# A change to a kernel

A Trainium2 kernel in raw Bass. Each change is traced through the code before it is run; then its result is given, and at the end why.

## The inputs

From the reference program:

~~~python
D_MODEL = 2048
BATCH = 1
SEQ = 128
DEPTH = 1
DEC_BATCH = 1
DEC_SEQ = 256
PAST_LEN = 128
GRID_W = 64
D_MIX = D_MODEL
GLA_WIDTH = D_MIX // 2
GLA_HEADS = 4
GLA_DV = GLA_WIDTH // GLA_HEADS
GLA_DK = GLA_DV // 2
GLA_KDIM = GLA_HEADS * GLA_DK
GLA_RANK = 16
GLA_TAU = 16.0
GLA_CHUNK = 64
HY_WIDTH = D_MIX - GLA_WIDTH
HY_ORDER = 2
HY_SHORT = 3
HY_BANDS = 16
HY_PE_DIM = 1 + 2 * HY_BANDS
HY_FILTER_HIDDEN = 64
HY_TARGET = 1e-2
HY_FAST_PCT = 0.3
HY_SLOW_PCT = 1.5
N_GROUPS = 4
EXP_PER_GROUP = 4
N_EXPERTS = N_GROUPS * EXP_PER_GROUP
TOP_K_IN_GROUP = 2
D_EXPERT = D_MODEL // 4
N_IN_COLS = 2 * GLA_KDIM + 2 * GLA_WIDTH + 2 * GLA_RANK + (HY_ORDER + 1) * HY_WIDTH
EPS = 1e-6
kernel_name = 'hybrid_gla_hyena_hmoe_diffusion_step'
~~~

The reference program's inputs, by name, type and shape:

~~~text
x_prompt: float32 [1, 128, 2048]
x_sample: float32 [1, 256, 2048]
c: float32 [1, 2048]
state_gla_fwd: float32 [1, 1, 4, 128, 256]
state_gla_bwd: float32 [1, 1, 4, 128, 256]
c_ctx: float32 [2048]
w_ada: float32 [1, 2048, 12288]
b_ada: float32 [1, 12288]
g_pre_mix: float32 [1, 2048]
g_post_mix: float32 [1, 2048]
g_pre_ffn: float32 [1, 2048]
g_post_ffn: float32 [1, 2048]
w_in: float32 [1, 2048, 6176]
w_dec_f: float32 [1, 16, 512]
b_dec_f: float32 [1, 512]
w_dec_b: float32 [1, 16, 512]
b_dec_b: float32 [1, 512]
g_gla: float32 [1, 256]
hy_conv_w: float32 [1, 3, 3072]
hy_conv_b: float32 [1, 3072]
hy_w1: float32 [1, 33, 64]
hy_b1: float32 [1, 64]
hy_w2: float32 [1, 64, 64]
hy_b2: float32 [1, 64]
hy_w3: float32 [1, 64, 4096]
hy_freq: float32 [1, 64]
hy_bias: float32 [1, 2, 1024]
g_hy: float32 [1, 1024]
w_out: float32 [1, 2048, 2048]
w_router_grp: float32 [1, 2048, 4]
b_router_grp: float32 [1, 4]
w_router_exp: float32 [1, 2048, 16]
b_router_exp: float32 [1, 16]
w_exp_gate: float32 [1, 16, 2048, 512]
w_exp_up: float32 [1, 16, 2048, 512]
w_exp_down: float32 [1, 16, 512, 2048]
~~~

## The kernel

This version passes the check below. Parts that the changes do not touch are left out, as marked.

~~~python
import math
from contextlib import ExitStack
import numpy as np
import concourse.bass as bass
from concourse import mybir
F32 = mybir.dt.float32
I32 = mybir.dt.int32
ALU = mybir.AluOpType
ACT = mybir.ActivationFunctionType
AX = mybir.AxisListType
P = 128
D = 2048
KT = D // P
SEQ, DEC = 128, 256
NT = (SEQ + DEC) // P
TOK = NT * P
COND = [0, 1, 1]
HEADS, DK, DV, CHUNK = 4, 128, 256, 64
NCH = TOK // CHUNK
# ... lines 20 to 23 left out
BANDS, HID = 16, 64
PE_DIM = 1 + 2 * BANDS
NG, EPG = 4, 4
NE = NG * EPG
DE = 512
EPS = 1e-6
NCOL = 512
COL_Q, COL_K, COL_V, COL_G = 0, 512, 1024, 2048
COL_LR, COL_HY = 3072, 3104
SLOT = 4096
RING = 3
BLK = 64
# ... lines 36 to 41 stand in the diff
PI_SAFE = 3.1415925
TILES = [[0], [1, 2]]
NROW = 6
COS, SIN, COS_ODD, SIN_ODD, BACK = 0, 1, 2, 3, 4
NTAB = 10
def shape_constants():
    ident = np.eye(P, dtype=np.float32)
    tri = np.triu(np.ones((P, P), np.float32), 1)
    sel = np.zeros((P, 2, P), np.float32)
    for j in range(4):
        for c in range(2):
            sel[32 * j + c, c] = 1
    total = np.zeros((P, 32), np.float32)
    for j in range(4):
        total[32 * j + np.arange(NG + NE), np.arange(NG + NE)] = 1
# ... lines 57 to 64 stand in the diff
    masks[:, 0] = same & (i[:, None] <= i[None, :])
    masks[:, 1] = same & (i[:, None] >= i[None, :])
    w = (i + 0.5) * np.pi / P
    even, odd = np.outer(i, w), np.outer(i + 0.5, w)
    ahead = [np.cos(even), np.sin(even), np.cos(odd), np.sin(odd)]
    back = [m.T / n for m, n in zip(ahead[:2] + ahead, (P, P, 2 * P, 2 * P, 2 * P, 2 * P))]
    dft = np.stack(ahead + back, 1)
    pe, decay = np.zeros((PE_DIM, TOK), np.float32), np.zeros((P, NT, HYW), np.float32)
    bands = np.linspace(1e-4, BANDS - 1, BANDS, dtype=np.float32).astype(np.float64)
    rate = np.abs(np.linspace(math.log(1e-2) / 1.5, math.log(1e-2) / 0.3, HYW, dtype=np.float32))
    for tiles in TILES:
        n = P * len(tiles)
        for a, t in enumerate(tiles):
            taps = (len(tiles) * i + a).astype(np.float64)
            ang = (2 * np.pi * taps / n)[:, None] * bands
            t01 = taps / (n - 1)
            pe[:, t * P:(t + 1) * P] = np.concatenate([t01[:, None], np.cos(ang), -np.sin(ang)], 1).T
            decay[:, t] = np.exp(-t01[:, None] * rate.astype(np.float64))
    return dict(k_base=base, k_masks=masks, k_dft=dft.astype(np.float32).reshape(P, -1), k_pe=pe, k_decay=decay)
N_ROWS = BLK + MAXB + 2 + TOK // BLK + MAXB + 1
class Engine:
    def __init__(self, eng, step_sem):
        self.e, self.step, self.n, self.last = eng, step_sem, {}, None
    def op(self, ins, sem=None):
        sem = self.step if sem is None else sem
        ins.then_inc(sem, 1)
        self.n[sem.name] = self.n.get(sem.name, 0) + 1
        self.last = (sem, self.n[sem.name])
    def sync(self):
        self.e.wait_ge(*self.last)
# ... lines 95 to 99 left out
AT_GAIN = AT_MOD + 6 * NCOL
# ... lines 101 to 103 left out
def build(nc, T):
    ctx = ExitStack()
    with ctx:
        def sb(name, shape, dt=F32):
            return ctx.enter_context(nc.sbuf_tensor("s_" + name, shape, dt))
        sems = {}
        def S(name):
            if name not in sems:
                sems[name] = ctx.enter_context(nc.semaphore(name))
            return sems[name]
        mem = sb("mem", [P, MEM])
        ring_mem = mem[:, 0:AT_ARENA]
        arena = mem[:, AT_ARENA:AT_HT]
# ... lines 117 to 123 stand in the diff
        attm = sb("attm", [P, 2, 2, P])
        sT = sb("sT", [P, KT, 32])
        modT = sb("modT", [P, 2, 2, KT])
        colA = sb("colA", [P, 50])
        colB = sb("colB", [P, 96])
        hdn = sb("hdn", [P, TOK])
        stat = sb("stat", [P, 64])
        decs = sb("decs", [P, 2, HEADS, NCH])
        one_col = sb("one_col", [P, 2, 32])
        slot_i = sb("slot_i", [P, 2, NT], I32)
        wpair = sb("wpair", [P, 2, NT])
# ... lines 135 to 140 stand in the diff
        sel = base[:, 2 * P:4 * P].rearrange("p (c m) -> p c m", c=2)
        total = base[:, 4 * P:4 * P + 32]
        at_row = 4 * P + 32
        pos_row = base[:, at_row:at_row + BLK]
        blk_row = base[:, at_row + BLK:at_row + BLK + MAXB + 2]
# ... lines 146 to 151 stand in the diff
            assert start + n <= ARENA, (start, n)
            v = arena[0:rows, start:start + n]
            if len(shape) == 1:
                return v
            names = "abcde"[:len(shape)]
            sizes = dict(zip(names, shape))
# ... lines 158 to 161 left out
        w1s = region(24576, HID, rows=PE_DIM)
        w2s = region(24640, 2 * HID, rows=HID)
        pe_sb = region(24768, TOK, rows=PE_DIM)
        ftmp = region(23552, 2, TOK)
        rowsA = region(25856, P, rows=50)
        rowsB = region(25984, P, rows=96)
# ... lines 168 to 193 left out
        def at(start, *shape, rows=P):
            v = mem[0:rows, start:start + int(np.prod(shape))]
# ... lines 196 to 198 left out
        br = mem[:, AT_GAIN + 512:AT_GAIN + 512 + NG + NE]
        rt_at = [AT_GAIN + 544]
        rT = region(23040, TOK)
        def small(*shape):
            v = at(rt_at[0], *shape)
            rt_at[0] += int(np.prod(shape))
            assert rt_at[0] <= MEM
            return v
        r_log, r_ex, r_grp = small(NT, NG + NE), small(2, NT, 4), small(NT, 4)
        r_t4, r_pri, r_oh = small(NT, 4), small(NT, 4), small(2, NT, 4)
        r_top, r_t1, r_pg, r_m2 = small(NT), small(NT), small(NT), small(NT)
        r_one, r_pair, r_slot = small(2, NT, NE), small(NT, NE), small(NT, NE)
# ... lines 211 to 216 stand in the diff
        def weights(e, j):
            i = (LOADS_A_EXPERT * e + j) % len(MOE_SLOTS)
            return mem[:, MOE_SLOTS[i]:MOE_SLOTS[i] + SLOT].rearrange("p (k n) -> p k n", k=8 if j < 4 else 2)
        hgT = at(43008, KT, BLK)
        heT = at(43008 + KT * BLK, 4, BLK)
        hg = at(AT_MOD, D, rows=BLK)
        he = at(AT_MOD + D, DE, rows=BLK)
        sg = at(AT_GAIN + 512, DE, rows=BLK)
        ysl = at(AT_GAIN + 1024, 2, NCOL)
        yga_at = [MOE_SLOTS[i] + o for i in (6, 7, 8) for o in (0, D)]
# ... lines 227 to 232 stand in the diff
        uses, used = {}, {b: [] for b in range(8)}
        def nth_read(reader, key):
            names = used[uses[key][0]]
            return sum(reader in uses[k][1] for k in names[:uses[key][2]])
        def wait_read(eng, reader, key):
            eng.wait_ge(S(f"free_{reader}{uses[key][0]}"), nth_read(reader, key))
        def take(pe, bank, key, readers=("dve",)):
            assert key not in uses, key
            if used[bank]:
                for r in uses[used[bank][-1]][1]:
                    wait_read(pe, r, used[bank][-1])
            uses[key] = (bank, readers, len(used[bank]) + 1)
            used[bank].append(key)
        def filled(key):
            return S(f"full{uses[key][0]}")
        def read(eng, key):
            bank, _, nth = uses[key]
            eng.wait_ge(S(f"full{bank}"), nth)
            return bank
        def freed(reader, key):
            return S(f"free_{reader}{uses[key][0]}")
# ... lines 254 to 256 left out
        def next_slot(pe, src):
            i = len(loads)
            slot = i % RING if i < KT else (i - KT + 1) % 2
            nth = 1 + sum(n == slot for n, _ in loads)
# ... lines 261 to 263 left out
        def slot_done(ins, key=None):
            if key is None:
                n = 1 + sum(s is S("ring_used") for s, _ in released)
                ins.then_inc(S("ring_used"), 1)
                released.append((S("ring_used"), n))
            else:
                ins.then_inc(filled(key), 1)
                released.append((filled(key), uses[key][2]))
# ... lines 272 to 280 left out
        CHUNKS, PIECES = 16, 4
# ... lines 282 to 289 left out
        def piece_src(n):
            q, a, b = chunk_place(n // PIECES)
            rows = n % PIECES * 4 * P
# ... lines 293 to 303 left out
        def wait_chunk_summed(eng, m):
            if m in CLOSING:
                bank, _, nth = uses[chunk_key(m)]
# ... lines 307 to 316 left out
        def _(pe):
            mm, tr = nc.tensor.matmul, nc.tensor.transpose
# ... lines 319 to 321 left out
            tr(ps[:, 5, 0:50], rowsA, ident[0:50, 0:50]).then_inc(filled("colA"), 1)
            pe.wait_ge(S("in_rowsB"), 32)
            take(pe, 4, "colB")
            tr(ps[:, 4, 0:96], rowsB, ident[0:96, 0:96]).then_inc(filled("colB"), 1)
            pe.wait_ge(S("in_mlp"), 16 * 9)
            take(pe, 3, "hid1")
            mm(ps[0:HID, 3, 0:TOK], w1s, pe_sb, start=True, stop=True).then_inc(filled("hid1"), 1)
            def ada_sum(m):
# ... lines 330 to 340 left out
                mi.then_inc(filled(key) if m in CLOSING else S("chunk_summed"), 1)
            ada_at = [0]
            def ada_step():
# ... lines 344 to 346 left out
                for n in range(8):
# ... lines 348 to 353 left out
                    if k == KT - 1 and n == 3:
                        m.then_inc(filled(key), 1)
                slot_done(m, key if k == KT - 1 else None)
            def x_turn(kt):
# ... lines 358 to 360 left out
                m.then_inc(filled(f"xT{kt}"), 1)
            pe.wait_ge(S("sT_ready"), 2)
            for k in range(KT):
                ada_step()
                if k == KT - 8:
                    pe.wait_ge(S("hid_ready"), 1)
                    take(pe, 3, "hid2")
                    mm(ps[:, 3, 0:TOK], w2s, ftmp[0:HID, 1, :], start=True, stop=True).then_inc(filled("hid2"), 1)
# ... lines 369 to 372 left out
            def mod_columns(q, bank):
# ... lines 374 to 376 left out
                m.then_inc(filled(f"modT{q}"), 1)
# ... lines 378 to 381 left out
            def project_half(key, kind, w, col0, kh, readers=("act",), between=None, banks=(0, 1, 2, 3)):
                n = 4 if kind == "fm" else NT
                v = next_slot(pe, w_block(w, kh * 8 * P, col0))
                for m_ in range(n):
# ... lines 386 to 400 left out
                    if kh == 1 and m_ < n - 1:
                        m.then_inc(filled(bk), 1)
# ... lines 403 to 415 left out
            m.then_inc(filled("lr"), 1)
            wait_read(pe, "act", "lr")
            pe.wait_ge(S("in_dec"), 128)
            for d in range(2):
                for h in range(HEADS):
                    take(pe, 4 + h % 2, f"la{d}{h}", ("act", "dve"))
                    mm(ps[:, 4 + h % 2, 0:TOK], wdec[:, d, h * DK:(h + 1) * DK], lrT,
                       start=True, stop=True).then_inc(filled(f"la{d}{h}"), 1)
# ... lines 424 to 426 left out
            for d in range(2):
                pe.wait_ge(S("ks_ready"), d + 1)
                for t in range(NT):
# ... lines 430 to 432 left out
                    m.then_inc(filled(f"ks{d}{t}"), 1)
            project("g0", "tm", w_in, COL_G)
            project("g1", "tm", w_in, COL_G + NCOL)
            def gla_updates(h):
                wait_read(pe, "act", "ks12")
                wait_read(pe, "act", "v1_2")
                for i in range(5):
                    for d in range(2):
# ... lines 441 to 445 left out
                        m.then_inc(filled(f"upd{h}{i}{d}"), 1)
            def gla_scores(h, t):
# ... lines 448 to 451 left out
                m.then_inc(filled(f"att{h}{t}"), 1)
            def gla_output(h, t):
# ... lines 454 to 467 left out
                m.then_inc(filled(f"o{h}{t}"), 1)
# ... lines 469 to 475 left out
            def hy_turn(hb, part):
                wait_read(pe, "dve", f"hy{hb}{part}_3")
                for t in range(NT):
# ... lines 479 to 483 left out
                    m.then_inc(filled(key), 1)
            def transform(src, table, key, bank, readers):
                take(pe, bank, key, readers)
                mm(ps[:, bank, :], dft[:, table, :], src, start=True, stop=True).then_inc(filled(key), 1)
            def filter_taps(ho):
# ... lines 489 to 491 left out
                for t in range(NT):
                    for d in range(2):
                        half, key = slice(HID * d, HID * (d + 1)), f"f{ho}{t}{d}"
                        take(pe, (7, 4, 5, 6, 7, 4)[2 * t + d], key)
                        mm(ps[:, uses[key][0], :], hdn[half, t * P:(t + 1) * P], w3[half, :], start=True,
                           stop=True).then_inc(filled(key), 1)
            def filter_norms(ho):
                pe.wait_ge(S("absf_ready"), NT * (ho + 1))
                for s, tiles in enumerate(TILES):
# ... lines 501 to 503 left out
                    m.then_inc(filled(f"norm{ho}{s}"), 1)
# ... lines 505 to 520 left out
            def conv_back(ho):
                for t in range(NT):
# ... lines 523 to 527 left out
                    m.then_inc(filled(f"c{ho}{t}"), 1)
# ... lines 529 to 544 left out
            def turn_y(g, banks):
                pe.wait_ge(*((S("ygla_ready"), NT * HEADS), (S("yhy_ready"), NT))[g])
                for kt in range(8):
# ... lines 548 to 554 left out
                    m.then_inc(filled(f"yT{g}{kt}"), 1)
# ... lines 556 to 574 left out
            for t in range(NT):
                pe.wait_ge(S("x2_scaled"), t + 1)
                for g in range(4):
# ... lines 578 to 582 left out
                    m.then_inc(filled(key), 1)
# ... lines 584 to 587 left out
            for k in range(KT):
                j = k % 4
                m = mm(ps[32 * j:32 * j + 32, 5, 0:TOK], wr[:, k, :], hT[:, k, :], start=(k < 4), stop=(k >= KT - 4),
                       skip_group_check=True)
            m.then_inc(filled("routerT"), 1)
            def turn_back(t):
                for g in range(4):
                    key, bank = f"h2{t}{g}", (0, 1, 2, 4)[g]
                    take(pe, bank, key, ("act",))
                    for i in range(4):
                        m = tr(ps[:, bank, i * P:(i + 1) * P], hT[:, 4 * g + i, t * P:(t + 1) * P], ident)
                    m.then_inc(filled(key), 1)
            turn_back(0)
            wait_read(pe, "act", "routerT")
            take(pe, 6, "router")
            for t in range(NT):
                m = mm(ps[:, 6, t * 32:t * 32 + 32], rT[:, t * P:(t + 1) * P], total, start=True, stop=True,
                       skip_group_check=True)
            m.then_inc(filled("router"), 1)
# ... lines 607 to 609 left out
            take(pe, 3, "rank")
            for t in range(NT):
                for s in range(t + 1):
                    mm(ps[:, 3, t * NE:(t + 1) * NE], tri if s == t else ones[:, :], r_pair[:, s, :], start=(s == 0),
                       stop=(s == t), skip_group_check=True)
            for s in range(NT):
                m = mm(ps[:, 3, NT * NE:(NT + 1) * NE], ones[:, :], r_pair[:, s, :], start=(s == 0),
                       stop=(s == NT - 1), skip_group_check=True)
            m.then_inc(filled("rank"), 1)
            def turn_rows():
                for i in range(2):
                    for q in range(8):
                        k = 8 * i + q
                        m = tr(ps[:, 2 + i, q * BLK:(q + 1) * BLK], hg[:, k:D:KT], ident[0:BLK, 0:BLK])
                    m.then_inc(S("x_turns"), 1)
            pe.wait_ge(S("slots_ready"), 1)
            take(pe, 7, "index")
            mm(ps[0:BLK, 7, 0:MAXB + 1], ones[:, 0:BLK], none_row, start=True, stop=False)
# ... lines 628 to 633 stand in the diff
            for j in range(LOADS_A_EXPERT):
                pe.sem_inc(S(f"used{j}"), 1)
            pe.sem_inc(S("x_turns"), 1)
            pe.wait_ge(S("x_gathered"), 16)
            turn_rows()
            def weights_in(e, j):
                i = LOADS_A_EXPERT * e + j
                pe.wait_ge(S(f"w{i % len(MOE_SLOTS)}"), 16 * (i // len(MOE_SLOTS) + 1))
            def expert_block(e, b):
                pe.wait_ge(S("he_ready"), b + 1)
                pe.wait_ge(S("x_turned"), b * 2 + 2)
                for kh in range(2):
                    for which in range(2):
                        weights_in(e, 2 * kh + which)
                    for k in range(8):
                        for which in range(2):
                            half = slice(BLK * which, BLK * (which + 1))
                            m = mm(ps[half, 0, :], hgT[:, kh * 8 + k, :], weights(e, 2 * kh + which)[:, k, :],
                                   start=(kh + k == 0), stop=(kh * 8 + k == KT - 1), skip_group_check=True)
                            if k == 7:
                                m.then_inc(S(f"used{2 * kh + which}"), 1)
                pe.wait_ge(S("x_gathered"), b * 16 + 32)
                pe.nop(nofuse=True)
                turn_rows()
                pe.wait_ge(S("he_ready"), b + 2)
                pe.nop(nofuse=True)
                for q in range(4):
                    m = tr(ps[:, 1, q * BLK:(q + 1) * BLK], he[:, q:DE:4], ident[0:BLK, 0:BLK])
                m.then_inc(S("he_turns"), 1)
                pe.wait_ge(S("he_turned"), b + 2)
                pe.wait_ge(S("y_read_act"), b + 1)
                pe.wait_ge(S("y_read_dve"), b + 1)
# ... lines 666 to 674 stand in the diff
            first = 0
            for e in range(NE):
                end = pe.value_load(tab_i[0:1, e:e + 1], min_val=1, max_val=MAXB)
                with pe.Fori(first, end) as b:
                    expert_block(e, b)
                first = end
            pe.wait_ge(S("y_read_act"), nblk + 1)
            pe.wait_ge(S("y_read_dve"), nblk + 1)
            pe.nop(nofuse=True)
            for c in range(2):
                for j in range(4):
                    key = f"gate1{j}{c}"
                    take(pe, 4 * c + j, key)
                    mm(ps[:, 4 * c + j, :], sel[32 * j:32 * j + 2, c, :], mod[32 * j:32 * j + 2, 5, :],
                       start=True, stop=True).then_inc(filled(key), 1)
        @block.sync
        def _(sp):
            sp.dma_start(rowsA[0:16, :], T["c_ctx"].rearrange("(k p) -> k p", p=P)).then_inc(S("in_rowsA"), 16)
            sp.dma_start(rowsA[16:32, :], T["c"][0].rearrange("(k p) -> k p", p=P)).then_inc(S("in_rowsA"), 16)
            sp.dma_start(rowsA[32:40, :], T["g_hy"][0].rearrange("(k p) -> k p", p=P)).then_inc(S("in_rowsA"), 16)
            sp.dma_start(rowsA[40:42, :], T["g_gla"][0].rearrange("(k p) -> k p", p=P)).then_inc(S("in_rowsA"), 16)
            sp.dma_start(rowsA[42:46, :], T["b_dec_f"][0].rearrange("(k p) -> k p", p=P)).then_inc(S("in_rowsA"), 16)
            sp.dma_start(rowsA[46:50, :], T["b_dec_b"][0].rearrange("(k p) -> k p", p=P)).then_inc(S("in_rowsA"), 16)
            sp.dma_start(base[:, :], T["k_base"]).then_inc(S("in_base"), 16)
# ... lines 699 to 740 left out
            sp.wait_ge(filled("router"), uses["router"][2])
# ... lines 742 to 761 left out
        def _(pool):
# ... lines 763 to 767 left out
            g.op(nc.gpsimd.memset(ones[:, :], 1.0))
# ... lines 769 to 777 left out
            bias = T["b_ada"][0].rearrange("(q j n) -> j q n", j=4, n=NCOL)
            for c in range(2):
                pool.dma_start(mod[c:P:32, :, :], bias).then_inc(S("in_rows"), 16)
            for i, name in enumerate(("g_pre_mix", "g_post_mix", "g_pre_ffn", "g_post_ffn")):
                for c in range(2):
                    pool.dma_start(gain[c:P:32, i, :], T[name].rearrange("a (j n) -> (a j) n", j=4)
# ... lines 784 to 787 left out
            for j in range(4):
                r = 32 * j
                pool.dma_start(wdec[r:r + RANK, 0, :], T["w_dec_f"][0]).then_inc(S("in_dec"), 16)
                pool.dma_start(wdec[r + RANK:r + 2 * RANK, 1, :], T["w_dec_b"][0]).then_inc(S("in_dec"), 16)
            pool.dma_start(masks[:, :, :], T["k_masks"]).then_inc(S("in_masks"), 16)
            w3v = T["hy_w3"][0].rearrange("h (d o c) -> h d o c", d=2, o=2)
# ... lines 794 to 799 left out
            for h in range(HEADS):
                if h == 0:
                    pool.wait_ge(S("ks_ready"), 2)
                else:
                    wait_read(pool, "dve", f"o{h - 1}2")
                for d, name in enumerate(("state_gla_fwd", "state_gla_bwd")):
                    pool.dma_start(Sst[:, d, 2, :], T[name][0, 0, h]).then_inc(S("in_s0"), 16)
# ... lines 807 to 815 stand in the diff
            pool.dma_start(dft, T["k_dft"].rearrange("p (i m) -> p i m", m=P)).then_inc(S("in_dft"), 16)
            for hb in range(2):
                for o in range(2):
                    ho = 2 * hb + o
                    cols = slice(hb * HALF, (hb + 1) * HALF)
                    if ho > 0:
                        pool.wait_ge(S("taps_read"), ho)
                        load_w3(hb, o)
                        if ho == 2:
                            pool.dma_start(decay, T["k_decay"][:, :, cols]).then_inc(S("in_decay"), 16)
                        pool.wait_ge(S("G_done"), ho)
                    pool.dma_start(biasr, T["hy_bias"][0, o:o + 1, cols].broadcast_to([P, HALF])).then_inc(S("in_bias"), 16)
# ... lines 828 to 842 left out
            wrg, wre = T["w_router_grp"][0], T["w_router_exp"][0]
            pool.dma_start(wr[:, :, 0:NG], wrg.rearrange("(k p) n -> p k n", p=P)).then_inc(S("in_router"), 16)
            pool.dma_start(wr[:, :, NG:NG + NE], wre.rearrange("(k p) n -> p k n", p=P)).then_inc(S("in_router"), 16)
            pool.dma_start(br[:, 0:NG], T["b_router_grp"].broadcast_to([P, NG])).then_inc(S("in_router"), 16)
            pool.dma_start(br[:, NG:NG + NE], T["b_router_exp"].broadcast_to([P, NE])).then_inc(S("in_router"), 16)
            pool.wait_ge(S("h_stored"), 16 * NT)
            pool.wait_ge(S("tables_ready"), 1)
            wait_read(pool, "dve", "index")
            nblk = pool.value_load(tab_i[0:1, NE - 1:NE], min_val=NE, max_val=MAXB)
            last = pool.value_load(tab_i[0:1, NE - 2:NE - 1], min_val=1, max_val=MAXB - 1)
            def fetch(b):
                pool.wait_ge(S("x_turns"), b * 2 + 1)
                pool.nop(nofuse=True)
                nc.gpsimd.tensor_copy(idx_now[:, :], idx_i[:, bass.ds(b, 1)]).then_inc(S("idx_in"), 1)
                pool.wait_ge(S("idx_in"), b + 1)
                pool.nop(nofuse=True)
                pool.indirect_dma_start(out=hg, out_offset=None, in_=h_dram,
                                        in_offset=bass.IndirectOffsetOnAxis(ap=idx_now[:, :], axis=0),
                                        bounds_check=TOK - 1, oob_is_err=False).then_inc(S("x_gathered"), 16)
            def gather_y(index, tiles):
                for t in tiles:
                    for r in range(2):
                        i = r * NT + t
                        pool.indirect_dma_start(out=yga[t][r], out_offset=None, in_=y_dram,
# ... lines 867 to 887 stand in the diff
        @block.scalar
        def _(act):
            a = Engine(act, S("act_step"))
            A = nc.scalar.activation
            def load(dst, src, sem):
                act.dma_start(dst, src).then_inc(S(sem), 16)
            load(rowsB[0:72, :], T["hy_conv_w"][0].rearrange("j (m p) -> (j m) p", p=P), "in_rowsB")
            load(rowsB[72:96, :], T["hy_conv_b"][0].rearrange("(m p) -> m p", p=P), "in_rowsB")
            b2, freq = T["hy_b2"].rearrange("a h -> h a"), T["hy_freq"].rearrange("a h -> h a")
            for dst, src in ((w1s, T["hy_w1"][0]), (w2s[:, 0:HID], T["hy_w2"][0]), (w2s[:, HID:2 * HID], T["hy_w2"][0]),
                             (pe_sb, T["k_pe"]), (fcol[0:HID, 0:1], T["hy_b1"].rearrange("a h -> h a")),
# ... lines 899 to 923 left out
            def h_columns(name):
                for kt in range(KT):
                    b = read(act, f"{name}{kt}")
# ... lines 927 to 970 left out
            for hb, part, ho in HYENA_BLOCKS:
# ... lines 972 to 976 left out
                for m_ in range(4):
                    key, c = f"hy{hb}{part}_{m_}", part * 8 + hb * 4 + m_
                    b = read(act, key)
                    a.op(A(hyT[:, m_, :], ps[:, b, 0:TOK], ACT.Identity, bias=colB[:, 72 + c:73 + c],
                           scale=colB[:, 24 + c:25 + c]), freed("act", key))
# ... lines 982 to 998 left out
            def y_columns(g):
                for kt in range(8):
                    key = f"yT{g}{kt}"
                    b = read(act, key)
                    c = 40 + kt % 2 if g == 0 else 32 + kt
                    a.op(A(hT[:, 8 * g + kt, :], ps[:, b, 0:TOK], ACT.Copy, scale=colA[:, c:c + 1]), freed("act", key))
# ... lines 1005 to 1010 left out
            def h_columns2(t):
                for g in (0, 2):
                    b = read(act, f"h2T{t}{g}")
                    for i in range(4):
                        kt = 4 * g + i
                        a.op(A(hT[:, kt, t * P:(t + 1) * P], ps[:, b, i * P:(i + 1) * P], ACT.Identity,
                               bias=modT[:, 0, COND[t], kt:kt + 1], scale=modT[:, 1, COND[t], kt:kt + 1]),
                             freed("act", f"h2T{t}{g}") if i == 3 else None)
# ... lines 1019 to 1026 stand in the diff
            for nb in range(4):
                for t in range(NT):
                    key = f"wo{nb}_{t}"
                    b = read(act, key)
# ... lines 1031 to 1036 stand in the diff
                    if nb == 3:
                        norm_tile(t)
            h_columns2(1)
            h_columns2(2)
            b = read(act, "routerT")
            a.op(A(rT, ps[:, b, 0:TOK], ACT.Copy), freed("act", "routerT"))
            def h_rows(t):
                for g in range(4):
                    b = read(act, f"h2{t}{g}")
                    a.op(A(h_tm[:, t, g * NCOL:(g + 1) * NCOL], ps[:, b, :], ACT.Copy), freed("act", f"h2{t}{g}"))
# ... lines 1047 to 1049 left out
            h_rows(1)
            h_rows(2)
            def turned(value):
                for i in range(2):
                    act.wait_ge(S("x_turns"), value + i)
                    A(hgT[:, 8 * i:8 * i + 8, :].rearrange("p k s -> p (k s)"), ps[:, 2 + i, :],
# ... lines 1056 to 1064 stand in the diff
                act.wait_ge(S("he_ready"), b + 1)
# ... lines 1066 to 1078 stand in the diff
            weigh(0)
            for t in range(NT):
                if t + 1 < NT:
                    weigh(t + 1)
                act.wait_ge(S("y_added"), t + 1)
                squares(yga[t][0], y_sb[:, 0, :], 32 + t)
# ... lines 1085 to 1087 left out
        def _(dve):
# ... lines 1089 to 1091 left out
            def inverse_roots(col, n):
                rms_n[0] += 1
                dve.wait_ge(S("rms"), rms_n[0])
                v.op(ve.reciprocal(stat[:, col:col + n], stat[:, col:col + n]))
                v.sync()
            v.op(ve.memset(stat[:, 62:63], EPS), S("eps_ready"))
            b = read(dve, "colA")
            v.op(ve.tensor_copy(colA[:, :], ps[:, b, 0:50]), freed("dve", "colA"))
            b = read(dve, "colB")
            v.op(ve.tensor_copy(colB[:, :], ps[:, b, 0:96]), freed("dve", "colB"))
            def sine_argument(key, bcol, n_rows):
                b = read(dve, key)
                u, n = ftmp[0:n_rows, 0, :], ftmp[0:n_rows, 1, :]
                v.op(ve.tensor_scalar(u, ps[0:n_rows, b, 0:TOK], fcol[0:n_rows, bcol:bcol + 1], fcol[0:n_rows, 2:3],
                                      ALU.add, ALU.mult),
                     freed("dve", key))
# ... lines 1108 to 1140 left out
            def ada_pieces(m, which):
# ... lines 1142 to 1144 left out
                for i in which:
                    n = PIECES * m + i
                    dve.wait_ge(S(f"piece{n % 2}"), 32 * (n // 2 + 1))
                    for k in range(4):
                        for c in range(2):
# ... lines 1150 to 1152 left out
                            else:
                                if c == 0:
                                    v.sync()
                                last = (k == 3 and c == 1)
# ... lines 1157 to 1159 left out
                if which[-1] == PIECES - 1:
                    dve.sem_inc(S("chunk_ready"), 1)
# ... lines 1162 to 1191 left out
            LAST = (CHUNK - 1, 0)
            chunks = lambda x: x.rearrange("p h (c s) -> p (h c) s", s=CHUNK)
            for d in range(2):
# ... lines 1195 to 1201 left out
                last = chunks(Bb[d])[:, :, LAST[d]:LAST[d] + 1].to_broadcast([P, HEADS * NCH, CHUNK])
# ... lines 1203 to 1219 left out
            def state_updates(h):
                for i in range(5):
# ... lines 1222 to 1225 left out
                    for d in range(2):
                        c, old, new = SCAN[d][i]
                        key = f"upd{h}{i}{d}"
                        upd, sem = ps[:, read(dve, key), 0:DV], freed("dve", key)
# ... lines 1230 to 1272 left out
            def filter_sums(ho, meanwhile):
# ... lines 1274 to 1280 left out
                dve.sem_inc(S("taps_read"), 1)
# ... lines 1282 to 1287 left out
                dve.wait_ge(filled(f"norm{ho}1"), uses[f"norm{ho}1"][2])
# ... lines 1289 to 1388 left out
            def h_columns2(t):
                for g in (1, 3):
                    b = read(dve, f"h2T{t}{g}")
                    for i in range(4):
                        kt = 4 * g + i
                        v.op(ve.tensor_scalar(hT[:, kt, t * P:(t + 1) * P], ps[:, b, i * P:(i + 1) * P],
                                              modT[:, 1, COND[t], kt:kt + 1], modT[:, 0, COND[t], kt:kt + 1],
                                              ALU.mult, ALU.add), freed("dve", f"h2T{t}{g}") if i == 3 else None)
# ... lines 1397 to 1413 left out
            for nb in range(4):
# ... lines 1415 to 1422 left out
                for t in range(NT):
                    b = read(dve, f"wo{nb}_{t}")
                    v.op(ve.tensor_tensor(y_sb[:, t, js], y_sb[:, t, js], ps[:, b, :], ALU.mult), freed("dve", f"wo{nb}_{t}"))
                    if nb == 3:
                        v.sync()
                        norm_tile(t)
            h_columns2(1)
            h_columns2(2)
            for i in range(4):
                v.op(ve.memset(r_pri[:, :, i:i + 1], float(4 - i)))
            b = read(dve, "router")
            lg = ps[:, b, 0:NT * 32].rearrange("p (t e) -> p t e", e=32)[:, :, 0:NG + NE]
            dve.wait_ge(S("in_router"), 64)
            def step(ins, sem=None):
                v.op(ins, sem)
                v.sync()
            def over(x, n):
                return x.unsqueeze(2).to_broadcast([P, NT, n])
            step(ve.tensor_tensor(r_log, lg, br.unsqueeze(1).to_broadcast([P, NT, NG + NE]), ALU.add), freed("dve", "router"))
            def first_largest(x, out, top):
                step(ve.tensor_reduce(top, x, AX.X, ALU.max))
                step(ve.tensor_tensor(r_t4, x, over(top, 4), ALU.is_equal))
                step(ve.tensor_tensor(r_t4, r_t4, r_pri, ALU.mult))
                step(ve.tensor_reduce(r_t1, r_t4, AX.X, ALU.max))
                step(ve.tensor_tensor(out, r_t4, over(r_t1, 4), ALU.is_equal))
            glog, elog = r_log[:, :, 0:NG], r_log[:, :, NG:NG + NE]
            first_largest(glog, r_grp, r_top)
            step(ve.tensor_tensor(r_ex[:, 0], glog, over(r_top, 4), ALU.subtract))
# ... lines 1451 to 1455 left out
            step(ve.tensor_reduce(r_ex[:, 1].rearrange("p t e -> p (t e)"), r_sel.rearrange("p t (e g) -> p (t e) g", g=NG),
                                  AX.X, ALU.add))
            step(ve.tensor_reduce(r_top, r_ex[:, 1], AX.X, ALU.max))
            step(ve.tensor_tensor(r_ex[:, 1], r_ex[:, 1], over(r_top, 4), ALU.subtract), S("exp_arg"))
            dve.wait_ge(S("exp_done"), 1)
            step(ve.tensor_reduce(r_pg, r_ex[:, 0], AX.X, ALU.add))
            step(ve.reciprocal(r_pg, r_pg))
            first_largest(r_ex[:, 1], r_oh[:, 0], r_top)
# ... lines 1464 to 1480 stand in the diff
                                  over_row.unsqueeze(1).to_broadcast([P, NE, TOK // BLK]), ALU.is_gt))
            step(ve.tensor_reduce(r_nb, r_cmp, AX.X, ALU.add))
            step(ve.tensor_tensor_scan(r_end, ones[:, 0:NE], r_nb, 0.0, ALU.mult, ALU.add))
            step(ve.tensor_tensor(r_first, r_end, r_nb, ALU.subtract))
            rank = ps[:, b, 0:NT * NE].rearrange("p (t e) -> p t e", e=NE)
            step(ve.scalar_tensor_tensor(out=r_slot, in0=r_first.unsqueeze(1).to_broadcast([P, NT, NE]), scalar=float(BLK),
                                         in1=rank, op0=ALU.mult, op1=ALU.add), freed("dve", "rank"))
# ... lines 1488 to 1490 left out
            step(ve.tensor_reduce(r_sl, r_one.rearrange("p r t e -> p (r t) e"), AX.X, ALU.add))
# ... lines 1492 to 1495 left out
            v.op(ve.tensor_tensor(r_blk, r_step[:, :, 0:MAXB + 1], r_step[:, :, 1:MAXB + 2], ALU.subtract))
            step(ve.scalar_tensor_tensor(out=r_pos, in0=r_n, scalar=-float(BLK), in1=r_sl, op0=ALU.mult, op1=ALU.add))
            for i in range(2 * NT):
                v.op(ve.tensor_scalar(r_tok[:, i, :], pos_row, r_pos[:, i:i + 1], tok_less[:, i % NT:i % NT + 1],
                                      ALU.is_equal, ALU.mult), S("slots_ready") if i == 2 * NT - 1 else None)
# ... lines 1501 to 1507 stand in the diff
            step(ve.tensor_tensor(r_pos, r_sl, r_n, ALU.add))
            v.op(ve.tensor_copy(early_i[:, :], r_pos))
            step(ve.tensor_tensor(r_n, r_sl, r_n, ALU.subtract))
            step(ve.tensor_scalar(r_n, r_n, float(NO_ROW), None, ALU.add))
            step(ve.tensor_copy(late_i[:, :], r_n), S("slots_split"))
            dve.wait_ge(S("tables_ready"), 1)
            nblk = dve.value_load(tab_i[0:1, NE - 1:NE], min_val=NE, max_val=MAXB)
            for name in ("he_ready", "he_turned", "y_read_dve"):
                dve.sem_inc(S(name), 1)
            with dve.Fori(0, nblk) as b:
                dve.wait_ge(S("used3"), b + 2)
                dve.wait_ge(S("sg_ready"), b + 1)
                ve.tensor_tensor(he, sg, ps[0:BLK, 0, :], ALU.mult).then_inc(S("he_ready"), 1)
# ... lines 1521 to 1529 stand in the diff
                y0, y1 = yga[t]
                dve.wait_ge(S(f"y_gathered{t}1"), 32 if t == 0 else 16)
                v.op(ve.scalar_tensor_tensor(out=y0, in0=y1, scalar=wpair[:, 1, t:t + 1], in1=y0, op0=ALU.mult,
                                             op1=ALU.add), S("y_added"))
                v.sync()
                if t < 2:
                    for j in range(4):
                        read(dve, f"gate1{j}{t}")
# ... lines 1538 to 1548 left out
_INS = ["x_prompt", "x_sample", "c", "state_gla_fwd", "state_gla_bwd", "c_ctx", "w_ada", "b_ada", "g_pre_mix",
# ... lines 1550 to 1552 left out
_OUTS = [("y_prompt", (1, SEQ, D)), ("y_sample", (1, DEC, D)), ("new_fwd", (1, 1, HEADS, DK, DV)),
         ("new_bwd", (1, 1, HEADS, DK, DV))]
def kernel(**inputs):
# ... lines 1556 to 1558 left out
    arrays = {name: np.ascontiguousarray(inputs[name]) for name in _INS}
    arrays.update(shape_constants())
    T = {name: nc.dram_tensor("in_" + name, a.shape, mybir.dt.from_np(a.dtype), kind="ExternalInput").ap()
         for name, a in arrays.items()}
    for name, shape in _OUTS:
        T[name] = nc.dram_tensor("out_" + name, shape, F32, kind="ExternalOutput").ap()
    build(nc, T)
    r = run_bass_kernel_spmd(nc, [{"in_" + name: a for name, a in arrays.items()}], core_ids=[0])
    return tuple(r.results[0]["out_" + name] for name, _ in _OUTS)
~~~

## The check

Each version is built for the chip and then run in the instruction-level simulator with its race detector on. The run must end, and the outputs must be finite and agree with the reference within bounds. A version can fail by a data race, a semaphore race, a deadlock, NaN or inf, wrong values, a read of memory that it has not written, or a refusal by the build. The simulator fills memory that was never written with NaN and refuses most reads of bytes that still belong to an earlier tile.

## Change 1, to the kernel above

~~~diff
--- before.py
+++ after.py
@@ -36,6 +36,7 @@
 MAXB = NE + (2 * TOK - 2) // BLK
 Y_ROWS = NE * BLK + 3 * DEC
 NO_ROW = 4096
+FILLS = Y_ROWS // DEC
 MAGIC = 1.5 * 2.0 ** 23
 TWO_PI_HI = 6.28125
 TWO_PI_LO = 2 * math.pi - TWO_PI_HI
@@ -57,8 +58,11 @@
     rows = np.concatenate([np.arange(BLK) - BLK, BLK * np.arange(MAXB + 2), BLK * np.arange(TOK // BLK) + 0.5,
                            np.full(MAXB + 1, TOK / P)])
     rows[BLK + MAXB + 2] = -0.5
+    i_half = np.arange(P)[:, None]
     tokens = np.arange(P)[:, None] + P * np.arange(NT)[None, :] - TOK
-    base = np.concatenate([ident, tri, sel.reshape(P, 2 * P), total, np.tile(rows, (P, 1)), tokens], 1).astype(np.float32)
+    store = 2 * (i_half % BLK + BLK * np.arange(MAXB)[None, :]) + i_half // BLK
+    base = np.concatenate([ident, tri, sel.reshape(P, 2 * P), total, np.tile(rows, (P, 1)), tokens, store],
+                          1).astype(np.float32)
     masks = np.zeros((P, 2, P), np.int32)
     i = np.arange(P)
     same = (i[:, None] // CHUNK) == (i[None, :] // CHUNK)
@@ -117,7 +121,7 @@
         hT = mem[:, AT_HT:AT_MOD].rearrange("p (k t) -> p k t", k=KT)
         mod = mem[:, AT_MOD:AT_GAIN].rearrange("p (q n) -> p q n", q=6)
         gain = mem[:, AT_GAIN:MEM].rearrange("p (q n) -> p q n", q=4)
-        base = sb("base", [P, 4 * P + 32 + N_ROWS + NT])
+        base = sb("base", [P, 4 * P + 32 + N_ROWS + NT + MAXB])
         masks = sb("masks", [P, 2, P], I32)
         ones = sb("ones", [P, P])
         reset = sb("reset", [P, TOK])
@@ -135,6 +139,8 @@
         tab_i = sb("tab_i", [P, NE], I32)
         idx_i = sb("idx_i", [BLK, MAXB + 1], I32)
         idx_now = sb("idx_now", [BLK, 1], I32)
+        store_i = sb("store_i", [P, MAXB + 2], I32)
+        store_now = sb("store_now", [P, 1], I32)
         early_i = sb("early_i", [P, 2 * NT], I32)
         late_i = sb("late_i", [P, 2 * NT], I32)
         ident, tri = base[:, 0:P], base[:, P:2 * P]
@@ -146,6 +152,7 @@
         over_row = base[:, at_row + BLK + MAXB + 2:at_row + BLK + MAXB + 2 + TOK // BLK]
         none_row = base[:, at_row + N_ROWS - MAXB - 1:at_row + N_ROWS]
         tok_less = base[:, at_row + N_ROWS:at_row + N_ROWS + NT]
+        store_row = base[:, at_row + N_ROWS + NT:at_row + N_ROWS + NT + MAXB]
         ps = ctx.enter_context(nc.psum_tensor("ps", [P, 8, NCOL], F32))
         def region(start, *shape, rows=P):
             n = int(np.prod(shape))
@@ -211,6 +218,7 @@
         r_nb, r_end, r_first, r_cmp = small(NE), small(NE), small(NE), small(NE, TOK // BLK)
         r_sl, r_n, r_pos = small(2 * NT), small(2 * NT), small(2 * NT)
         r_step, r_blk, r_tok = small(2 * NT, MAXB + 2), small(2 * NT, MAXB + 1), small(2 * NT, BLK)
+        r_store = small(MAXB)
         r_sel = at(rt_at[0], NT, EPG * NG)
         small(NT * EPG * NG)
         junk = region(25600, DV)
@@ -227,6 +235,7 @@
         yga = [[at(yga_at[2 * t + r], D) for r in range(2)] for t in range(NT)]
         h_dram = nc.dram_tensor("h_rows", [TOK, D], F32).ap()
         y_dram = nc.dram_tensor("y_slots", [Y_ROWS, D], F32).ap()
+        y_halves = y_dram.rearrange("r (c n) -> (r c) n", c=2)
         gate_dram = nc.dram_tensor("gate_rows", [2, D], F32).ap()
         x_rows = [T["x_prompt"][0], T["x_sample"][0, 0:P], T["x_sample"][0, P:2 * P]]
         out_rows = [T["y_prompt"][0], T["y_sample"][0, 0:P], T["y_sample"][0, P:2 * P]]
@@ -628,6 +637,11 @@
             for i in range(2 * NT):
                 m = mm(ps[0:BLK, 7, 0:MAXB + 1], r_tok[:, i, :], r_blk[:, i, :], start=False, stop=(i == 2 * NT - 1))
             m.then_inc(filled("index"), 1)
+            take(pe, 6, "index_low")
+            mm(ps[BLK:P, 6, 0:MAXB + 1], ones[:, 0:BLK], none_row, start=True, stop=False)
+            for i in range(2 * NT):
+                m = mm(ps[BLK:P, 6, 0:MAXB + 1], r_tok[:, i, :], r_blk[:, i, :], start=False, stop=(i == 2 * NT - 1))
+            m.then_inc(filled("index_low"), 1)
             wait_read(pe, "act", "h223")
             pe.wait_ge(S("tables_ready"), 1)
             nblk = pe.value_load(tab_i[0:1, NE - 1:NE], min_val=NE, max_val=MAXB)
@@ -666,9 +680,9 @@
                 for kh in range(2):
                     weights_in(e, 4 + kh)
                     for k in range(2):
-                        for n in range(4):
-                            half = slice(BLK * (n % 2), BLK * (n % 2 + 1))
-                            m = mm(ps[half, 4 + n // 2, :], heT[:, 2 * kh + k, :],
+                        for n in (0, 2, 1, 3):
+                            half = slice(BLK * (n // 2), BLK * (n // 2 + 1))
+                            m = mm(ps[half, 4 + n % 2, :], heT[:, 2 * kh + k, :],
                                    weights(e, 4 + kh)[:, k, n * NCOL:(n + 1) * NCOL],
                                    start=(kh + k == 0), stop=(kh + k == 2), skip_group_check=True)
                     m.then_inc(S(f"used{4 + kh}"), 1)
@@ -807,9 +821,9 @@
                 wait_read(pool, "dve", f"upd{h}11")
                 for d, name in enumerate(("new_fwd", "new_bwd")):
                     pool.dma_start(T[name][0, 0, h], Sst[:, d, 1, :]).then_inc(S("state_out"), 16)
-            for i in range(3):
-                rows = slice((NE * BLK) + i * DEC, (NE * BLK) + (i + 1) * DEC)
-                pool.dma_start(y_dram[rows, :], T["x_sample"][0]).then_inc(S("y_filled"), 16)
+            for i in range(FILLS):
+                rows = slice(i * DEC, (i + 1) * DEC)
+                pool.dma_start(y_dram[rows, :], T["x_sample"][0]).then_inc(S("y_stored"), 16)
             wait_read(pool, "dve", "o32")
             wait_read(pool, "act", "o32")
             pool.dma_start(decay, T["k_decay"][:, :, 0:HALF]).then_inc(S("in_decay"), 16)
@@ -867,21 +881,40 @@
                                                 in_offset=bass.IndirectOffsetOnAxis(ap=index[:, i:i + 1], axis=0),
                                                 bounds_check=Y_ROWS - 1, oob_is_err=False
                                                 ).then_inc(S(f"y_gathered{t}{r}"), 16)
-            with pool.Fori(0, nblk) as b:
+            def store(i):
+                pool.wait_ge(S("y_read_act"), i)
+                pool.nop(nofuse=True)
+                pool.wait_ge(S("y_read_dve"), i)
+                pool.nop(nofuse=True)
+                nc.gpsimd.tensor_copy(store_now[:, :], store_i[:, bass.ds(i, 1)]).then_inc(S("store_in"), 1)
+                pool.wait_ge(S("store_in"), i + 1)
+                pool.nop(nofuse=True)
+                pool.indirect_dma_start(out=y_halves, out_offset=bass.IndirectOffsetOnAxis(ap=store_now[:, :], axis=0),
+                                        in_=ysl.rearrange("p a n -> p (a n)"), in_offset=None,
+                                        bounds_check=2 * Y_ROWS - 1, oob_is_err=False).then_inc(S("y_stored"), 16)
+            with pool.Fori(0, 2) as b:
                 fetch(b)
+            pool.wait_ge(S("store_rows"), 1)
+            for _ in range(2):
+                pool.sem_inc(S("store_in"), 1)
+            with pool.Fori(2, nblk) as b:
+                fetch(b)
+                store(b)
             pool.wait_ge(S("in_gate"), 16 * NT)
             pool.wait_ge(S("x_gathered"), nblk * 16)
             pool.nop(nofuse=True)
             pool.dma_start(gate_dram[1:2, 0:1], gate_dram[0:1, 0:1]).then_inc(S("x_gathered"), 16)
-            pool.wait_ge(S("y_stored"), last * 32 + 1)
+            store(nblk)
+            pool.wait_ge(S("y_stored"), last * 16 + 16 * FILLS)
             pool.nop(nofuse=True)
             pool.wait_ge(S("slots_split"), 1)
             i = LOADS_A_EXPERT * NE - 1
             pool.wait_ge(S(f"w{i % len(MOE_SLOTS)}"), 16 * (i // len(MOE_SLOTS) + 1))
             gather_y(early_i, range(1))
+            store(nblk + 1)
             for r in range(2):
                 pool.wait_ge(S(f"y_gathered0{r}"), 16)
-            pool.wait_ge(S("y_stored"), nblk * 32 + 1)
+            pool.wait_ge(S("y_stored"), nblk * 16 + 16 * FILLS)
             pool.nop(nofuse=True)
             gather_y(late_i, range(1))
             gather_y(slot_i.rearrange("p r t -> p (r t)"), range(1, NT))
@@ -1019,8 +1052,6 @@
             def norm_tile(t):
                 act.wait_ge(S("squares_summed"), t + 1)
                 roots(24 + t, 1, D)
-                if t == 2:
-                    h_columns2(0)
                 act.wait_ge(S("x2_ready"), t + 1)
                 squares(x_sb[:, t, :], h_tm[:, t, :], 28 + t)
                 roots(28 + t, 1, D)
@@ -1031,6 +1062,8 @@
                     wait_read(act, "dve", key)
                     if (nb, t) == (0, 0):
                         a.sync()
+                    if (nb, t) == (3, 2):
+                        h_columns2(0)
                     c = 36 + 4 * t + nb
                     a.op(A(h_tm[:, t, nb * NCOL:(nb + 1) * NCOL], ps[:, b, :], ACT.Square,
                            accum_out=stat[:, c:c + 1]), freed("act", key))
@@ -1056,9 +1089,7 @@
                       ACT.Copy).then_inc(S("x_turned"), 1)
             act.wait_ge(S("tables_ready"), 1)
             nblk = act.value_load(tab_i[0:1, NE - 1:NE], min_val=NE, max_val=MAXB)
-            act.wait_ge(S("y_filled"), 16 * 3)
             act.sem_inc(S("y_read_act"), 1)
-            act.sem_inc(S("y_stored"), 1)
             turned(2)
             with act.Fori(0, nblk) as b:
                 act.wait_ge(S("used3"), b + 2)
@@ -1066,13 +1097,8 @@
                 A(sg, ps[BLK:2 * BLK, 0, :], ACT.Silu).then_inc(S("sg_ready"), 1)
                 turned(b * 2 + 4)
                 act.wait_ge(S("used5"), b + 2)
-                act.wait_ge(S("y_stored"), b * 32 + 1)
+                act.wait_ge(S("y_stored"), b * 16 + 16 * FILLS)
                 A(ysl[:, 0, :], ps[:, 4, :], ACT.Copy).then_inc(S("y_read_act"), 1)
-                act.wait_ge(S("y_read_act"), b + 2)
-                act.wait_ge(S("y_read_dve"), b + 2)
-                rows = y_dram[bass.ds(b * BLK, BLK), :].rearrange("r (a c n) -> r a c n", a=2, c=2)
-                for c in range(2):
-                    act.dma_start(rows[:, :, c, :], ysl[c * BLK:(c + 1) * BLK, :, :]).then_inc(S("y_stored"), 16)
             def weigh(t):
                 act.wait_ge(S(f"y_gathered{t}0"), 32 if t == 0 else 16)
                 a.op(A(yga[t][0], yga[t][0], ACT.Copy, scale=wpair[:, 0, t:t + 1]), S("y_weighed"))
@@ -1464,17 +1490,17 @@
             step(ve.scalar_tensor_tensor(out=r_ex[:, 0], in0=r_oh[:, 0], scalar=-2.0, in1=r_ex[:, 1], op0=ALU.mult,
                                          op1=ALU.add))
             first_largest(r_ex[:, 0], r_oh[:, 1], r_m2)
-            step(ve.tensor_tensor(r_t1, r_m2, r_top, ALU.add))
-            step(ve.reciprocal(r_t1, r_t1))
-            step(ve.tensor_tensor(r_pg, r_pg, r_t1, ALU.mult))
-            step(ve.tensor_tensor(wpair[:, 0, :], r_pg, r_top, ALU.mult))
-            step(ve.tensor_tensor(wpair[:, 1, :], r_pg, r_m2, ALU.mult))
             for r in range(2):
                 for g in range(NG):
                     gg = r_grp[:, :, g:g + 1].to_broadcast([P, NT, EPG])
                     v.op(ve.tensor_tensor(r_one[:, r, :, g * EPG:(g + 1) * EPG], r_oh[:, r], gg, ALU.mult))
             v.sync()
             step(ve.tensor_tensor(r_pair, r_one[:, 0], r_one[:, 1], ALU.add), S("pairs_ready"))
+            step(ve.tensor_tensor(r_t1, r_m2, r_top, ALU.add))
+            step(ve.reciprocal(r_t1, r_t1))
+            step(ve.tensor_tensor(r_pg, r_pg, r_t1, ALU.mult))
+            step(ve.tensor_tensor(wpair[:, 0, :], r_pg, r_top, ALU.mult))
+            step(ve.tensor_tensor(wpair[:, 1, :], r_pg, r_m2, ALU.mult))
             b = read(dve, "rank")
             count = ps[:, b, NT * NE:(NT + 1) * NE]
             step(ve.tensor_tensor(r_cmp, count.unsqueeze(2).to_broadcast([P, NE, TOK // BLK]),
@@ -1501,7 +1527,13 @@
             v.op(ve.tensor_copy(tab_i[:, :], r_end), S("tables_ready"))
             v.op(ve.tensor_copy(slot_i.rearrange("p r t -> p (r t)"), r_sl))
             b = read(dve, "index")
-            v.op(ve.tensor_copy(idx_i[:, :], ps[0:BLK, b, 0:MAXB + 1]), freed("dve", "index"))
+            v.op(ve.tensor_copy(idx_i[:, :], ps[0:BLK, b, 0:MAXB + 1]))
+            v.op(ve.tensor_scalar(r_store[0:BLK, :], ps[0:BLK, b, 0:MAXB], float(TOK), 2.0 * NO_ROW, ALU.is_ge, ALU.mult),
+                 freed("dve", "index"))
+            b = read(dve, "index_low")
+            step(ve.tensor_scalar(r_store[BLK:P, :], ps[BLK:P, b, 0:MAXB], float(TOK), 2.0 * NO_ROW, ALU.is_ge, ALU.mult),
+                 freed("dve", "index_low"))
+            v.op(ve.tensor_tensor(store_i[:, 2:MAXB + 2], r_store, store_row, ALU.add), S("store_rows"))
             v.op(ve.tensor_scalar(r_first[:, 0:1], r_end[:, NE - 2:NE - 1], float(BLK), None, ALU.mult))
             v.sync()
             step(ve.tensor_scalar(r_n, r_sl, r_first[:, 0:1], float(NO_ROW), ALU.is_ge, ALU.mult))
@@ -1521,9 +1553,9 @@
                 dve.wait_ge(S("he_turns"), b + 1)
                 ve.tensor_copy(heT.rearrange("p k s -> p (k s)"), ps[:, 1, 0:4 * BLK]).then_inc(S("he_turned"), 1)
                 dve.wait_ge(S("used5"), b + 2)
-                dve.wait_ge(S("y_stored"), b * 32 + 1)
+                dve.wait_ge(S("y_stored"), b * 16 + 16 * FILLS)
                 ve.tensor_copy(ysl[:, 1, :], ps[:, 5, :]).then_inc(S("y_read_dve"), 1)
-            dve.wait_ge(S("y_stored"), nblk * 32 + 1)
+            dve.wait_ge(S("y_stored"), nblk * 16 + 16 * FILLS)
             dve.nop(nofuse=True)
             def combine(t):
                 dve.wait_ge(S("y_weighed"), t + 1)
~~~

### Trace

1. Hunks in order.
- `FILLS = Y_ROWS // DEC`.
- `base` gains MAXB `store` columns; new `store_i`, `store_now`, `store_row`, `r_store`, `y_halves`.
- PE: new group `index_low` in bank 6, partitions 64..127.
- PE down projection: column block n goes to half `n // 2`, bank `4 + n % 2`.
- Pool: fills cover all of `y_dram` and increment `y_stored`; new `store(i)`, split fetch loop, new `y_stored` waits.
- ACT: `h_columns2(0)` moves ahead of the Square of `wo3_2`; `y_filled` wait, `y_stored` +1 and the plain stores go; wait becomes `b * 16 + 16 * FILLS`.
- DVE: `wpair` steps move after `pairs_ready`; `r_store`, `store_i`, `store_rows`; new `y_stored` waits.

2. Constants. MAXB = 16 + 766 // 64 = 27. Y_ROWS = 1024 + 768 = 1792, FILLS = 7, so the fills give 112. `y_halves` is [3584, 1024], and `ysl` flattened is [128, 1024]. SBUF grows by 27 + 29 + 1 words a partition; the total cannot be formed, since MEM is left out. The assert in `small` meets 27 more words, also not checkable here.

3. Layout. Partition p < 64 of `ysl` holds bank 4 (n = 0) then bank 5 (n = 1): columns 0..1023 of slot row p. Partitions 64..127 hold n = 2 and n = 3: columns 1024..2047. The index is `2 * (p % 64 + 64 * blk) + p // 64`: block 0 gives 0 at p = 0 and 1 at p = 64; block 26, p = 127 gives 3455 ≤ 3583. Indices are unique. Empty slots add 8192 and exceed the bounds check, skipped under `oob_is_err=False`; their rows keep finite fill data. The two groups in one bank use quadrants 0-1 and 2-3, which the Trainium skill, "PSUM — Partial Sum Buffer", calls independent. The layout agrees with `y_dram`.

4. `index_low`. `take(pe, 6, ...)` waits for DVE's free of `router`, long past by `slots_ready`. DVE reads it after `read(dve, "index_low")`. `tables_ready` is raised before that read, so PE is not blocked in a cycle. PE's `index_low` matmuls in bank 6 touch a different bank from DVE's reads of `index` in bank 7. Both inputs of the `store_i` add start at partition 0; `step` syncs on `free_dve6` before it. The first `r_store[0:BLK]` write increments `free_dve7`, and this sync names only the later instruction; one DVE instruction stands between it and the read. Whether the detector carries the earlier completion along with the later one is not printed; the existing `v.op` then `step` pairs share one semaphore, and this one does not. A minor doubt stays.

5. Store counting. `y_read_act` and `y_read_dve` start at 1 and reach b + 2 after block b is copied. `store(i)` waits ≥ i, so it stores block i − 2, from column i of `store_i`, written as `2:MAXB + 2`. Trip b = 2: waits 2, column 2, block 0. `store_in` is 2 beforehand, the copy makes 3, the wait is 3. Last: `store(nblk + 1)` reads column at most 28 of 29, and `store_in` reaches nblk + 2. Columns 0 and 1 are never read. The values line up.

6. Deadlock? Pool order is fetch 0, fetch 1, then fetch b, store(b). `fetch(b)` needs `x_turns ≥ 2b + 1`: it is 3 after the first turn and 2j + 5 after the turn inside block j, so fetch(b) needs the turn in block b − 2. That turn needs `x_gathered ≥ 16(b − 2) + 32`, met by fetch(b − 1). store(b) needs the copies of block b − 2, which need `y_stored ≥ 16(b − 2) + 112`, the store of block b − 3, issued a trip earlier. At the end, the dummy DMA releases the turn in block nblk − 1, `store(nblk)` stores block nblk − 2, and `last ≤ nblk − 1` makes `last * 16 + 112` reachable. No cycle.

7. Is `store_now` rewritten while the previous scatter still uses it? `store(i)` waits for the copies of block i − 2, and ACT and DVE made those only after `y_stored ≥ 16(i − 2) + 112`, the completion of the scatter from `store(i − 1)`. For i = 3 that is 128, the first scatter. The same wait guards `ysl` against overwrite. It also keeps one scatter in flight at a time, and puts the first scatter after all seven fills (wait 112 at b = 0), so every waited value is met by a single set of increments. The `gather_y(early_i, ...)` reads rows below `r_end[NE-2] * 64` after those stores; `store(nblk + 1)` writes live rows of the last expert's block only. Physically these are disjoint; the late gather waits for `nblk * 16 + 112`.

8. The neighbours of the `store_in` increments. `for _ in range(2): pool.sem_inc(S("store_in"), 1)` precedes the first copy's increment in Pool program order, and the first wait is for 3, which needs all three. A wait for 3 has one meaning. The removed `y_filled` wait is replaced by the 112 term.

9. Moved `h_columns2(0)`. It waits for PE's `h2T00` and `h2T02`, which need `x2_scaled ≥ 1`, produced by `norm_tile(0)`, which both engines have already run at (3, 0). PE's `take` for those banks waits for the previous user's readers. If such a bank is the bank of `wo3_2`, whose readers include ACT, PE would wait on the Square now placed after `h_columns2(0)`: a deadlock. `project_half` defaults to banks (0, 1, 2, 3) with n = NT, so `wo3_2` would sit in bank 2 by default. The bank choices for `wo` and `h2T` stand in lines 556 to 582, left out. ACT needs g = 0 and g = 2, and PE issues g = 0, 1, 2 in order, so the question is open on the printed lines.

10. Does `h_columns2(0)` overwrite `hT` early? It writes `hT[:, kt, 0:128]`, the operand of the `wo` matmuls. `b = read(act, key)` for `wo3_2` comes before it in the loop, and PE's `h2T` transposes follow all `wo` matmuls; the Trainium skill, "TensorE: Matmul & The Clock Gate", states that matmuls complete in program order. That closes it. The `read` inside `h_columns2` binds a local `b`, so the Square keeps its bank. A bank shared between ACT and DVE is not newly created: `wait_read(act, "dve", key)` still precedes.

11. Moved `wpair` steps. They read `r_m2`, `r_top`, `r_pg`, none written by the `r_one` or `r_pair` lines; `r_t1` is scratch. ACT reads `wpair` after the gathers, which follow `slots_split`. Nothing changes in value.

12. Operands. `tensor_scalar` has one PSUM input and an fp32 SBUF output on the same partitions 64..127; the matmul output starts at partition 64. The scatter is on GpSimd, SBUF to DRAM, with an int32 index. `nblk + 1` and `bass.ds(i, 1)` are register expressions within the tile.

13. Weighing. No printed line yields a certain fault. The riskiest new access is the scatter reading `ysl` and `store_now`, closed by `y_stored ≥ b * 16 + 16 * FILLS` on ACT and DVE and the `y_read_*` waits in `store`. The remaining doubts are the unseen banks of step 9, the `r_store` ordering of step 4 and `store(nblk + 1)` beside the early gather. The forecast is a pass.

Verdict before the run: it passes the check (chance of passing: 62 in 100).

### Result

The version passed the check. It also gave the right result on a Trainium2 chip.

## Why change 1 passed

A near version failed with a data race:

~~~text
RaceCondition: Single-core race (core 0)
WRITE(s_store_now) without proper synchronization with prior op READ(s_store_now) that updates y_stored to 64, but this WRITE only waited on y_stored >= 48.
Prior Instruction I-5101 :  PL DMACopy out=[dt.float32@y_slots_set:[[1024, 3584], [1, 1024]]] in=[dt.float32@s_mem_set+48640:[[49664, 128], [1, 1024]], dt.int32@s_store_now_set:[[1, 128], [1, 1]], R[Pool_val_3583_5099]] queue=qPoolDynamic mode=Copy oob_is_err=False cce_op=AluOpType.bypass single_packet=False ant_dge_precooked=False  update:S[y_stored]+=16
[cut]
~~~

From that version to this one (the hunks that bear on the fault; 6 others are left out):

~~~diff
--- before.py
+++ after.py
@@ -37,4 +37,5 @@
 Y_ROWS = NE * BLK + 3 * DEC
 NO_ROW = 4096
+FILLS = Y_ROWS // DEC
 MAGIC = 1.5 * 2.0 ** 23
 TWO_PI_HI = 6.28125
@@ -881,11 +882,11 @@
                                                 bounds_check=Y_ROWS - 1, oob_is_err=False
                                                 ).then_inc(S(f"y_gathered{t}{r}"), 16)
-            def store(b):
-                nc.gpsimd.tensor_copy(store_now[:, :], store_i[:, bass.ds(b, 1)]).then_inc(S("store_in"), 1)
-                pool.wait_ge(S("store_in"), b + 1)
+            def store(i):
+                pool.wait_ge(S("y_read_act"), i)
                 pool.nop(nofuse=True)
-                pool.wait_ge(S("y_read_act"), b + 2)
+                pool.wait_ge(S("y_read_dve"), i)
                 pool.nop(nofuse=True)
-                pool.wait_ge(S("y_read_dve"), b + 2)
+                nc.gpsimd.tensor_copy(store_now[:, :], store_i[:, bass.ds(i, 1)]).then_inc(S("store_in"), 1)
+                pool.wait_ge(S("store_in"), i + 1)
                 pool.nop(nofuse=True)
                 pool.indirect_dma_start(out=y_halves, out_offset=bass.IndirectOffsetOnAxis(ap=store_now[:, :], axis=0),
@@ -1095,5 +1098,5 @@
                 turned(b * 2 + 4)
                 act.wait_ge(S("used5"), b + 2)
-                act.wait_ge(S("y_stored"), b * 16 + 48)
+                act.wait_ge(S("y_stored"), b * 16 + 16 * FILLS)
                 A(ysl[:, 0, :], ps[:, 4, :], ACT.Copy).then_inc(S("y_read_act"), 1)
             def weigh(t):
@@ -1551,7 +1554,7 @@
                 ve.tensor_copy(heT.rearrange("p k s -> p (k s)"), ps[:, 1, 0:4 * BLK]).then_inc(S("he_turned"), 1)
                 dve.wait_ge(S("used5"), b + 2)
-                dve.wait_ge(S("y_stored"), b * 16 + 48)
+                dve.wait_ge(S("y_stored"), b * 16 + 16 * FILLS)
                 ve.tensor_copy(ysl[:, 1, :], ps[:, 5, :]).then_inc(S("y_read_dve"), 1)
-            dve.wait_ge(S("y_stored"), nblk * 16 + 48)
+            dve.wait_ge(S("y_stored"), nblk * 16 + 16 * FILLS)
             dve.nop(nofuse=True)
             def combine(t):
~~~

The easiest place to break is the one-column index tile `store_now`, which every scatter reads and the next `store` rewrites. In the near version the `tensor_copy` into `store_now` stood first in `store(b)`, ahead of the `y_read_act` and `y_read_dve` waits. The message names that pair: a WRITE of `s_store_now` against the READ by I-5101, the scatter that raises `y_stored` to 64 (three fills give 48, the first scatter adds 16), while the write had only seen `y_stored >= 48`. Pool program order covered the issue of that DMA, not its completion.

The rule comes from the message: an engine instruction's write over bytes that a DMA reads must follow that DMA's completion. The Trainium skill, "DMA: Bandwidth & Descriptors", agrees that the completion semaphore is the ordering an author has.

This version puts `pool.wait_ge(S("y_read_act"), i)` and `pool.wait_ge(S("y_read_dve"), i)` ahead of the copy. Value i means block i − 2 is copied into `ysl`, and ACT and DVE copy it only after `y_stored >= b * 16 + 16 * FILLS`. For i = 3, b = 1, that is 16 + 112 = 128, the first scatter complete. The older `idx_now` is guarded alike: `fetch` waits on `x_turns`, which PE raises after `x_gathered`. Whether the near version misbehaves on a chip: not run.

The trace in hindsight. One clause of step 4 is false: "the existing `v.op` then `step` pairs share one semaphore" does not hold for the `r_pri` memsets, which are followed by a `step` on `freed("dve", "router")`. Its doubt also had a printed precedent across engines: PE reads all six `r_tok` writes after waiting on `slots_ready`, which only the last of them increments. Step 7 decided it: it traced `store_now` through the `y_read_*` waits to `y_stored` ≥ 128 at i = 3, the very order the near version lacked. The counts of steps 2, 3, 5 and 6 recount correctly (27, 1792, 112, 3455).

Step 9 rested on left-out bank lines and step 2 on the left-out MEM; the pass settles both: no deadlock, no refusal. The detector also accepted the `r_store[0:BLK]` ordering doubted in step 4 and `store(nblk + 1)` beside the early gather in step 7. Step 3 assumed that `oob_is_err=False` skips out-of-range rows; the right outputs bear that out for these inputs.

To carry over. When a loop reuses one index tile for an indirect DMA, check that the copy refilling it stands after a wait that implies the previous DMA's full completion count, directly or through another engine, and run that chain for the second trip.
